# A change to a kernel

A Trainium2 kernel in Tile. Each change is traced through the code before it is run; then its result is given, and at the end why.

## The inputs

From the reference program:

~~~python
D_MODEL = 1024
BATCH = 1
SEQ = 512
DEPTH = 2
N_MIXERS = 2
N_MOBA = (DEPTH + 1) // 2
N_GDN = DEPTH // 2
MOBA_HEAD_DIM = 128
MOBA_HEADS = D_MODEL // MOBA_HEAD_DIM
MOBA_WIDTH = MOBA_HEADS * MOBA_HEAD_DIM
MOBA_BLOCK = 256
MOBA_TOP_K = 3
MOBA_Q_CHUNK = 64
MOBA_IN = 4 * MOBA_WIDTH
GDN_HEAD_DIM = 128
GDN_HEADS = D_MODEL // GDN_HEAD_DIM
GDN_WIDTH = GDN_HEADS * GDN_HEAD_DIM
GDN_CONV = 4
GDN_CHUNK = 64
GDN_IN = 4 * GDN_WIDTH + 2 * GDN_HEADS
DEEPNORM_ALPHA = (2.0 * DEPTH) ** 0.25
DEEPNORM_BETA = (8.0 * DEPTH) ** -0.25
LN_EPS = 1e-5
RMS_EPS = 1e-6
L2_EPS = 1e-6
ADA_INIT_SCALE = 0.1
NEG = -1e30
kernel_name = "hybrid_moba_gdn_adaln_deepnorm"
_drawn_inputs = setup_inputs
def setup_inputs(seed: int = 0) -> dict:
    key = jax.random.key(seed)
    ks = jax.random.split(key, 16)
    f32 = jnp.float32
    x = jax.random.normal(ks[0], (BATCH, SEQ, D_MODEL), f32)
    c = jax.random.normal(ks[1], (BATCH, D_MODEL), f32)
    ada_w = jax.random.normal(ks[2], (DEPTH, D_MODEL, 3 * D_MODEL), f32) * (ADA_INIT_SCALE * D_MODEL ** -0.5)
    ada_base = jnp.concatenate([jnp.zeros((2 * D_MODEL,), f32), jnp.ones((D_MODEL,), f32)])
    ada_b = ada_base[None, :] + 0.01 * jax.random.normal(ks[3], (DEPTH, 3 * D_MODEL), f32)
    ln_g = 1.0 + 0.01 * jax.random.normal(ks[4], (DEPTH, D_MODEL), f32)
    ln_b = 0.01 * jax.random.normal(ks[5], (DEPTH, D_MODEL), f32)
    moba_w_in = jax.random.normal(ks[6], (N_MOBA, D_MODEL, MOBA_IN), f32) * D_MODEL ** -0.5
    moba_w_out = jax.random.normal(ks[7], (N_MOBA, MOBA_WIDTH, D_MODEL), f32) * (MOBA_WIDTH ** -0.5 * DEEPNORM_BETA)
    gdn_w_in = jax.random.normal(ks[8], (N_GDN, D_MODEL, GDN_IN), f32) * D_MODEL ** -0.5
    gdn_conv_w = jax.random.normal(ks[9], (N_GDN, GDN_CONV, 3 * GDN_WIDTH), f32) * GDN_CONV ** -0.5
    gdn_a_log = jnp.log(jax.random.uniform(ks[10], (N_GDN, GDN_HEADS), f32, 1.0, 16.0))
    dt = jnp.exp(jax.random.uniform(ks[11], (N_GDN, GDN_HEADS), f32, math.log(1e-3), math.log(1e-1)))
    gdn_dt_bias = dt + jnp.log(-jnp.expm1(-dt))
    gdn_norm_w = 1.0 + 0.01 * jax.random.normal(ks[12], (N_GDN, GDN_HEAD_DIM), f32)
    gdn_w_out = jax.random.normal(ks[13], (N_GDN, GDN_WIDTH, D_MODEL), f32) * (GDN_WIDTH ** -0.5 * DEEPNORM_BETA)
    return {"x": x, "c": c, "ada_w": ada_w, "ada_b": ada_b, "ln_g": ln_g, "ln_b": ln_b,
            "moba_w_in": moba_w_in, "moba_w_out": moba_w_out,
            "gdn_w_in": gdn_w_in, "gdn_conv_w": gdn_conv_w, "gdn_a_log": gdn_a_log,
            "gdn_dt_bias": gdn_dt_bias, "gdn_norm_w": gdn_norm_w, "gdn_w_out": gdn_w_out}
def setup_inputs(seed=0):
    import zlib
    import numpy as np
    out = dict(_drawn_inputs(seed))
    spreads = {}
    factors = {'ln_g': 11.771, 'ln_b': 11.334, 'gdn_norm_w': 55.826}
    for name, (base, spread) in spreads.items():
        noise = np.random.default_rng([zlib.crc32(name.encode()), seed]).standard_normal(out[name].shape)
        drawn = base * np.exp(spread * noise) if base else spread * noise
        out[name] = __import__('jax').numpy.asarray(drawn.astype(out[name].dtype))
    for name, factor in factors.items():
        out[name] = (out[name] * factor).astype(out[name].dtype)
    return out
~~~

## The kernel

This version passes the check below. Parts that the changes do not touch are left out, as marked.

~~~python
from contextlib import ExitStack
import concourse.bass as bass
import concourse.tile as tile
from concourse import mybir
from concourse.masks import make_identity
from concourse._compat import with_exitstack
F32 = mybir.dt.float32
F32R = mybir.dt.float32r
BF16 = mybir.dt.bfloat16
AF = mybir.ActivationFunctionType
ALU = mybir.AluOpType
AX = mybir.AxisListType
PSUM = bass.MemoryType.PSUM
P = 128
S = 512
D = 1024
H = 8
KT = D // P
ST = S // P
GW = 256
NEG = -1e30
ALPHA = 4.0 ** 0.25
LN_EPS = 1e-5
RMS_EPS = 1e-6
L2_EPS = 1e-6
def flat(ap, dims, offset=0):
    return bass.AP(tensor=ap.tensor, offset=ap.offset + offset, ap=dims)
class Weave:
    LAT = 0.2
    def __init__(self):
        self.busy, self.free, self.marks, self.pieces = {}, {}, {}, []
    def slots(self, name, n):
        self.free[name] = [0.0] * n
    def give(self, name, t):
        self.free[name].append(t)
    def mark(self, name, t):
        self.marks[name] = t
    def add(self, rank, piece):
        p = [rank, len(self.pieces), piece, None]
        at = len(self.pieces)
        while at and self.pieces[at - 1][0] > rank:
            at -= 1
        self.pieces.insert(at, p)
        self._go(p, None)
    def _go(self, p, value):
        try:
            p[3] = p[2].send(value)
        except StopIteration:
            self.pieces.remove(p)
    def _settle(self):
        moved = True
        while moved:
            moved = False
            for p in list(self.pieces):
                kind, *arg = p[3]
                if kind == "slot":
                    f = self.free[arg[0]]
                    if f:
                        f.sort()
                        self._go(p, f.pop(0))
                        moved = True
                elif kind == "wait" and all(a in self.marks for a in arg):
                    self._go(p, max(self.marks[a] for a in arg))
                    moved = True
    def run(self, *until):
        while True:
            self._settle()
            if all(u in self.marks for u in until):
                return
            best, first = None, None
            for p in self.pieces:
                if p[3][0] in ("slot", "wait"):
                    continue
                start = max(self.busy.get(p[3][0], 0.0), p[3][2])
                if best is None or start < first - 1e-6:
                    best, first = p, start
            assert best is not None, [p[3] for p in self.pieces]
            engine, cost, _ = best[3]
            self.busy[engine] = first + cost
            self._go(best, first + cost + self.LAT)
class InOrder:
    def __init__(self, tc, engine):
        self._tc, self._engine = tc, engine
    def __getattr__(self, name):
        f = getattr(self._engine, name)
        def call(*args, **kwargs):
            r = f(*args, **kwargs)
            self._tc.keep_in_program_order(r)
            return r
        return call
def dve(n, ptr=0, fast=False):
    return 0.07 + 0.06 * ptr + n * (0.00052 if fast else 0.00104)
def act(n, ptr=0, acc=0):
    return 0.1 + 0.00083 * n + 0.09 * ptr + 0.1 * acc
def pool(n):
    return 0.1 + 0.00233 * n
@with_exitstack
def trunk(ctx: ExitStack, tc: tile.TileContext, x, c, ada_w, ada_b, ln_g, ln_b, moba_w_in, moba_w_out,
# ... lines 99 to 103 left out
    pl = Weave()
    DLAT = 2.0
    def dma(kb, dep=0.0):
        return "DMA", kb / 360.0, dep
    gp = ctx.enter_context(tc.tile_pool(name="gp", bufs=1))
    hp = ctx.enter_context(tc.tile_pool(name="hp", bufs=1))
    wp = ctx.enter_context(tc.tile_pool(name="wp", bufs=2))
    xp = ctx.enter_context(tc.tile_pool(name="xp", bufs=1))
    sm = ctx.enter_context(tc.tile_pool(name="sm", bufs=4))
    l1 = ctx.enter_context(tc.tile_pool(name="l1", bufs=1))
    ps = ctx.enter_context(tc.tile_pool(name="ps", bufs=2, space=PSUM))
    dr = ctx.enter_context(tc.tile_pool(name="dr", bufs=2, space=bass.MemoryType.DRAM))
    BUFS = {"mm": 3, "s": 2, "t": 2, "o": 1}
    def pst(tag, shape, name):
        return ps.tile(shape, F32, tag=tag, name=name, bufs=BUFS[tag])
    ident = gp.tile([P, P], F32, name="ident")
    make_identity(nc, ident)
    ones = gp.tile([P, P], F32, name="ones")
    ve.memset(ones, 1.0)
    mhalf = gp.tile([P, 1], F32, name="mhalf")
    ve.memset(mhalf, -0.5)
    row_s = ExitStack()
    rows = row_s.enter_context(tc.tile_pool(name="rw", bufs=1)).tile([56, P], F32, name="rows")
# ... lines 127 to 130 left out
    cols = gp.tile([P, 56], F32, name="cols")
    ve.tensor_copy(cols, tp)
    cs = gp.tile([P, 8], F32, name="cs")
    chalf = gp.tile([P, 8], F32, name="chalf")
    se.activation(cs, cols[:, 0:8], AF.Tanh, scale=0.5)
    ve.tensor_scalar_mul(chalf, cols[:, 0:8], 0.5)
    ve.scalar_tensor_tensor(cs, cs, 1.0, chalf, op0=ALU.add, op1=ALU.mult)
    colb = gp.tile([P, 2, 2, 8], F32, name="colb")
    for l in range(2):
        ve.tensor_copy(colb[:, l, 0], cols[:, 8 + 24 * l:16 + 24 * l])
        ve.tensor_scalar_add(colb[:, l, 1], cols[:, 16 + 24 * l:24 + 24 * l], 1.0)
    row_s.close()
    T0 = 5.0
    for e in ("PE", "DVE", "ACT"):
        pl.busy[e] = T0
    pl.busy["POOL"] = 2.0
    pl.busy["DMA"] = 1.0
    hH = hp.tile([P, KT, S], F32R, name="hH")
    hL = hp.tile([P, KT, S], F32R, name="hL")
    xn = xp.tile([P, ST, D], F32, name="xn")
    rcol = {}
    for name, n in (("mm", 0), ("s", 0), ("t", 1), ("o", 0), ("raw", 2), ("wp", 2), ("wx", 2), ("aw", 3), ("wr", 3),
                    ("wrs", 2), ("ht", 2), ("qT", 3), ("kT", 3), ("zT", 3), ("v", 2), ("pr", 2), ("pt", 2),
                    ("og", 1), ("ga", 1), ("ht1", 2), ("pre", 2), ("qc", 4), ("kc", 4), ("vc", 2), ("zs", 1),
                    ("o2", 1), ("ogp", 2)):
        pl.slots(name, n)
    groups = []
    wtile = {}
    def want(name, w, c0, slot, width=GW, r0=0, nk=KT, gate=None):
        groups.append((name, w, c0, slot, width, r0, nk, gate))
    raws = {}
    def fetch():
        for name, w, c0, slot, width, r0, nk, gate in groups:
            for h in range(2):
                t = yield "slot", "raw"
                t = yield dma(512, t)
                hk = nk // 2
                raw = wp.tile([P, 4 * GW], F32, tag="raw", name=f"raw_{name}{h}", bufs=2)
                k0 = r0 + P * hk * h
                sy.dma_start(raw.rearrange("p (k n) -> p k n", n=width),
                             w[k0:k0 + P * hk, c0:c0 + width].rearrange("(k p) n -> p k n", p=P))
                raws[name, h] = raw
                pl.mark(("raw", name, h), t + DLAT)
    def cut():
        for name, w, c0, slot, width, r0, nk, gate in groups:
            t0 = yield "slot", slot
            pool_ = wp if slot == "wp" else l0p["wx"]
            wh = pool_.tile([P, KT * GW], F32R, tag="wh", name=f"wh_{name}", bufs=2)
            wl = pool_.tile([P, KT * GW], F32R, tag="wl", name=f"wl_{name}", bufs=2)
            done = 0.0
            for h in range(2):
                t = yield "wait", ("raw", name, h)
                t = max(t, t0)
                raw = raws.pop((name, h))
                if gate is not None:
                    t = max(t, (yield "wait", ("gate", gate)))
                    hk = nk // 2
                    r3 = raw.rearrange("p (k n) -> p k n", n=width)
                    t = yield "POOL", pool(1024), t
                    ge.tensor_mul(r3, r3, gates[gate][:, None, c0:c0 + width].to_broadcast([P, hk, width]))
                ends = []
                for q in range(2):
                    sl = slice(q * 512, q * 512 + 512)
                    d = slice(1024 * h + q * 512, 1024 * h + q * 512 + 512)
                    e = yield "ACT", act(512), t
                    se.activation(wh[:, d], raw[:, sl], AF.Copy)
                    eng = "POOL" if q and gate is None else "DVE"
                    e = yield eng, (pool if eng == "POOL" else dve)(512), e
                    (ge if eng == "POOL" else ve).tensor_sub(wl[:, d], raw[:, sl], wh[:, d].bitcast(F32))
                    ends.append(e)
                pl.give("raw", max(ends))
                done = max(done, max(ends))
            wtile[name] = [a.rearrange("p (k n) -> p k n", n=width) for a in (wh, wl)]
            pl.mark(("w", name), done)
# ... lines 205 to 212 left out
    order1 = ["q0", "k0", "v0", "q1", "k1", "v1", "z0", "q2", "k2", "v2", "o0", "z1", "q3", "k3", "v3", "o1", "z2",
              "o2", "z3", "o3"]
    for sp_ in order1:
        s, p = sp_[0], int(sp_[1])
# ... lines 217 to 220 left out
    def mm3(o, lh, ll, rh, rl, first, last, **kw):
        te.matmul(o, lh, rh, start=first, stop=False, **kw)
        te.matmul(o, ll, rh, start=False, stop=False, **kw)
        te.matmul(o, lh, rl, start=False, stop=last, **kw)
    def proj_t(o, w, n, s0=0, s1=S, start=True, dep=0.0, **kw):
        wh, wl = w
        for k in range(KT):
            dep = max(dep, hmark.get((k // 2, s1 > 256), 0.0))
            e = yield "PE", 0.648 * (s1 - s0) / 512, dep
            mm3(o, wh[:, k, n * P:(n + 1) * P], wl[:, k, n * P:(n + 1) * P], hH[:, k, s0:s1], hL[:, k, s0:s1],
                start and k == 0, k == KT - 1, **kw)
        return e
    hmark = {}
    def proj_n(o, w, ah, al, st, k0=0, k1=KT, cols=slice(0, GW), kw0=0, dep=0.0, **kw):
        wh, wl = w
        n = cols.stop - cols.start
        for k in range(k0, k1):
            e = yield "PE", 0.648 * n / 512, dep
            mm3(o, ah[:, k, st * P:(st + 1) * P], al[:, k, st * P:(st + 1) * P], wh[:, k - kw0, cols],
                wl[:, k - kw0, cols], k == k0, k == k1 - 1, **kw)
        return e
    scale = P ** -0.5
    l0p = {}
    wx_s, op_s, st_s, at_s = (ExitStack() for _ in range(4))
    with tc.using_default_side("right"):
        l0p["wx"] = wx_s.enter_context(tc.tile_pool(name="wx", bufs=2))
    sp = st_s.enter_context(tc.tile_pool(name="st", bufs=2))
# ... lines 248 to 250 left out
    def first_mod(j):
        t = yield "slot", "aw"
        aw = sp.tile([P, KT, 2, P], F32, name="aw", bufs=3)
# ... lines 254 to 264 left out
        else:
            acc = sp.tile([P, 2, 2, P], F32, name="accj")
# ... lines 267 to 280 left out
        ab = sm.tile([P, 2], F32, name="ab0", bufs=8)
# ... lines 282 to 284 left out
    def first_h(j):
        js = slice(j * P, (j + 1) * P)
        e = yield dma(256)
        sy.dma_start(xn[:, :, js], x[:, js].rearrange("(t p) n -> p t n", p=P))
        e += DLAT
        t = yield "slot", "t"
        e = yield "PE", 0.44, max(e, t)
        xt = pst("t", [P, S], f"xt_ps{j}")
        for t in range(ST):
            te.transpose(xt[:, t * P:(t + 1) * P], xn[:, t, js], ident)
        e = max(e, (yield "wait", ("ab", j)), (yield "slot", "ht"))
        ab = first["ab", j]
        ht = sp.tile([P, S], F32, name="ht")
        e = yield "ACT", act(512, 2), e
        se.activation(ht, xt, AF.Identity, scale=ab[:, 1:2], bias=ab[:, 0:1])
        pl.give("t", e)
        e = yield "ACT", act(512), e
        se.activation(hH[:, j], ht, AF.Copy)
        e = yield "DVE", dve(512), e
        ve.tensor_sub(hL[:, j], ht, hH[:, j].bitcast(F32))
        pl.give("ht", e)
        pl.mark(("h", j), e)
    def first_w(j):
        js = slice(j * P, (j + 1) * P)
        t = yield "slot", "wr"
        wr = sp.tile([P, 3, GW], F32, name="wr", bufs=3)
        e = yield dma(384, t)
        sy.dma_start(wr, W0[js, 0:3 * D].rearrange("p (a b) -> p a b", b=D)[:, :, 0:GW])
        e = max(e + DLAT, (yield "slot", "wrs"))
        wh = sp.tile([P, 3, GW], F32R, name="wrh")
        wl = sp.tile([P, 3, GW], F32R, name="wrl")
        e = yield "ACT", act(768), e
        se.activation(wh, wr, AF.Copy)
        e = yield "POOL", pool(768), e
        ge.tensor_sub(wl, wr, wh.bitcast(F32))
        pl.give("wr", e)
        first["w", j] = wh, wl
        pl.mark(("w0", j), e)
    def first_mm(j):
        dep = yield "wait", ("h", j), ("w0", j)
        wh, wl = first["w", j]
        for n in range(4):
            e = yield "PE", 0.648, dep
            sl = slice((n % 2) * P, (n % 2 + 1) * P)
            mm3(zps[n], wh[:, n // 2, sl], wl[:, n // 2, sl], hH[:, j], hL[:, j], j == 0, j == KT - 1)
        for t in range(ST):
            e = yield "PE", 0.324, dep
            ts_ = slice(t * P, (t + 1) * P)
            mm3(zps[4 + t // 2][:, (t % 2) * GW:(t % 2 + 1) * GW], hH[:, j, ts_], hL[:, j, ts_], wh[:, 2], wl[:, 2],
                j == 0 and t % 2 == 0, j == KT - 1, skip_group_check=True)
        pl.give("wrs", e)
        if j == KT - 1:
            pl.mark("first", e)
    for j in range(KT):
        pl.add(10 + 4 * j, first_mod(j))
        pl.add(11 + 4 * j, first_h(j))
        pl.add(12 + 4 * j, first_w(j))
        pl.add(60 + j, first_mm(j))
    pl.run("first")
    st_s.close()
    pl.give("t", pl.marks["first"])
    at = at_s.enter_context(tc.tile_pool(name="at", bufs=2))
    with tc.using_default_side("right"):
        op = op_s.enter_context(tc.tile_pool(name="op", bufs=1))
    oH = op.tile([P, H, S], F32R, name="oH")
    oL = op.tile([P, H, S], F32R, name="oL")
    ident_bf = at.tile([P, P], BF16, name="ident_bf", bufs=1)
    ge.tensor_copy(ident_bf, ident)
    cmask = at.tile([P, P], BF16, name="cmask", bufs=1)
    ge.memset(cmask, 0.0)
    ge.affine_select(cmask, cmask, pattern=[[-1, P]], compare_op=ALU.is_ge, fill=NEG, base=0, channel_multiplier=1)
    gates = {0: xp.tile([P, D], F32, tag="gate", name="gate0")}
    sy.dma_start(gates[0], flat(ada_b, [[0, P], [1, D]], offset=2 * D))
    rows2 = at.tile([17, P], F32, name="rows2", bufs=1)
    sy.dma_start(rows2[0:8], ln_g[0].rearrange("(a b) -> a b", b=P))
    sy.dma_start(rows2[8:16], ln_b[0].rearrange("(a b) -> a b", b=P))
    sy.dma_start(rows2[16:17], gdn_norm_w)
    cols2 = gp.tile([P, 17], F32, name="cols2")
    g0c = cols2[:, 0:8]
    b0c = cols2[:, 8:16]
    nwh = gp.tile([P, 1], F32, name="nwh")
    def cols_2():
        t = yield "slot", "t"
        e = yield "PE", 0.2, max(t, pl.busy["PE"] + 8.0)
        tp2 = pst("t", [P, 17], "rows2_t")
        te.transpose(tp2, rows2, ident[:17, :17])
        e = yield "DVE", 0.3, e
        ve.tensor_copy(cols2, tp2)
        ve.tensor_scalar_mul(nwh, cols2[:, 16:17], 0.5)
        pl.give("t", e)
        pl.mark("cols2", e)
    tt = {}
    def keep_qk(seg, p, n, o, e, bank):
        e = max(e, (yield "slot", seg + "T"))
        e = yield "ACT", act(512), e
        t = at.tile([P, S], F32, tag=seg + "T", name=f"{seg}T{p}_{n}", bufs=3)
        se.activation(t, o, AF.Copy)
        pl.give(bank, e)
        tt[seg, 2 * p + n] = t
        pl.mark((seg, 2 * p + n), e)
    def keep_v(p, b, o, e, bank):
        if b == 0:
            e = max(e, (yield "slot", "v"))
            tt["v", p] = at.tile([P, ST, GW], F32, name=f"v{p}", tag="v", bufs=2)
        e = yield "ACT", act(512), e
        se.activation(tt["v", p][:, 2 * b:2 * b + 2].rearrange("p a b -> p (a b)"), o, AF.Copy)
        pl.give(bank, e)
        pl.mark(("v", p, b), e)
    def keep_z(p, n, o, e, bank):
        e = max(e, (yield "slot", "zT"))
        e = yield "ACT", act(512), e
        t = at.tile([P, S], F32, tag="zT", name=f"zT{p}_{n}", bufs=3)
        se.activation(t, o, AF.Tanh, scale=0.5)
        e = yield "DVE", dve(512), e
        ve.scalar_tensor_tensor(t, t, 1.0, o, op0=ALU.add, op1=ALU.mult)
        pl.give(bank, e)
        tt["z", 2 * p + n] = t
        pl.mark(("z", 2 * p + n), e)
# ... lines 403 to 421 left out
    def att(hd, i):
# ... lines 423 to 432 left out
        pr = at.tile([P, S], F32, name="pr")
        nm = sm.tile([P, 8], F32, name="nm")
        m, nb, rs, rv = nm[:, 0:1], nm[:, 1:2], nm[:, 2:3], nm[:, 3:4]
        if i < 2:
            e = yield "DVE", dve(n), e
# ... lines 438 to 443 left out
        else:
            vd, pen, rs2, gt = nm[:, 4:5], nm[:, 5:6], nm[:, 6:7], nm[:, 7:8]
            e = yield "DVE", dve(256), e
            ve.reduce_sum(gt, sp_[:, :256], axis=AX.X)
# ... lines 448 to 476 left out
        pt = at.tile([P, S], F32, name="pt")
# ... lines 478 to 488 left out
    def head(hd):
        e = yield "wait", ("q", hd), ("k", hd)
        e = yield "slot", "o"
        tt["o", hd] = pst("o", [P, S], f"o_ps{hd}")
        pl.mark(("o", hd), e)
        e = yield ("wait", ("z", hd)) + tuple(("pv", hd, i) for i in range(ST))
        for s in "qk":
            pl.give(s + "T", e)
        if hd % 2:
            pl.give("v", e)
        e = max(e, (yield "slot", "og"))
        og = at.tile([P, S], F32, name="og", bufs=1)
        e = yield "DVE", dve(512), e
        ve.scalar_tensor_tensor(og, tt["o", hd], 0.5, tt["z", hd], op0=ALU.mult, op1=ALU.mult)
        pl.give("o", e)
        pl.give("zT", e)
        e = yield "ACT", act(512), e
        se.activation(oH[:, hd], og, AF.Copy)
        e = yield "DVE", dve(512), e
        ve.tensor_sub(oL[:, hd], og, oH[:, hd].bitcast(F32))
        pl.give("og", e)
        pl.mark(("og", hd), e)
    gate1_row = dr.tile([1, D], F32, name="gate1_row", bufs=1)
    mod1 = {}
    def mods():
        for layer, seg in ((0, 2), (1, 0), (1, 1), (1, 2)):
            acc = at.tile([P, D], F32, tag="acc", name=f"acc{layer}_{seg}", bufs=1)
            for k in range(KT):
                t = yield "slot", "ga"
                e = yield dma(512, t)
                r = at.tile([P, D], F32, tag="ga", name=f"ga{layer}_{seg}_{k}", bufs=1)
# ... lines 520 to 530 left out
            if seg < 2:
# ... lines 532 to 537 left out
                mod1[seg] = gp.tile([P, 8], F32, name=f"mod1_{seg}")
# ... lines 539 to 541 left out
            if layer:
                t = yield "slot", "ga"
                e = max(e, (yield dma(4, t)) + DLAT)
                row = at.tile([P, D], F32, name="gate1r", tag="ga", bufs=1)
# ... lines 546 to 559 left out
                pl.give("mm", e)
            if layer:
                e = yield dma(4, e)
                sy.dma_start(gate1_row, row[0:1])
                pl.mark("gate1_row", e + DLAT)
            else:
                pl.mark(("gate", 0), e)
        e = max(e, (yield "wait", "cols2"))
        e = yield "DVE", 0.3, e
        A1 = gp.tile([P, 8], F32, name="A1")
        B1 = gp.tile([P, 8], F32, name="B1")
        ve.tensor_mul(A1, mod1[1], g0c)
        ve.tensor_mul(B1, mod1[1], b0c)
        ve.tensor_add(B1, B1, mod1[0])
        rcol["A"], rcol["B"] = A1, B1
        pl.mark("mods", e)
    e0 = pl.marks["first"]
    for n in range(4):
        pl.add(20, keep_qk("qk"[n // 2], 0, n % 2, zps[n], e0, "mm" if n < 3 else "s"))
    for b in range(2):
        pl.add(20, keep_v(0, b, zps[4 + b], e0, "s" if b == 0 else "o"))
    pl.add(45, cols_2())
    pl.add(58, fetch())
    pl.add(59, cut())
    for hd in range(H):
        pl.add(20 + hd, head(hd))
        for i in range(ST):
            pl.add(20 + hd, att(hd, i))
    pl.add(70, mods())
    pl.add(100, proj0())
    def evac(o, st, g2, name, first_, e):
        gs = slice(g2 * 512, g2 * 512 + 512)
        e = yield "DVE", dve(512), e
        if first_:
            ve.scalar_tensor_tensor(xn[:, st, gs], xn[:, st, gs], ALPHA, o, op0=ALU.mult, op1=ALU.add)
        else:
            ve.tensor_add(xn[:, st, gs], xn[:, st, gs], o)
        pl.give("mm", e)
        pl.mark((name, st, g2), e)
    def norm_stats(st, names):
        stt = sm.tile([P, 2, 6], F32, name="lnst")
        for q in range(2):
            e = yield ("wait",) + tuple((n, st, q) for n in names)
            e = yield "DVE", dve(512), e
            ve.bn_stats(stt[:, q], xn[:, st, q * 512:(q + 1) * 512])
        e = yield "DVE", 0.3, e
        mv = sm.tile([P, 2], F32, name="lnmv")
        ve.bn_aggr(mv, stt.rearrange("p a b -> p (a b)"))
        vr = sm.tile([P, 2], F32, name="lnve")
        ve.tensor_scalar_add(vr[:, 0:1], mv[:, 1:2], LN_EPS)
        e = yield "POOL", 0.3, e
        ge.tensor_tensor(vr[:, 1:2], vr[:, 0:1], mhalf, op=ALU.pow)
        return mv[:, 0:1], vr[:, 1:2], e
    def norm0(st, names):
        mu, rstd, e = yield from norm_stats(st, names)
        for q in range(2):
            qs = slice(q * 512, q * 512 + 512)
            e = yield "DVE", dve(512, 2, True), e - 0.2 * q
            ve.tensor_scalar(xn[:, st, qs], xn[:, st, qs], mu, rstd, op0=ALU.subtract, op1=ALU.mult)
        pl.mark(("xn", st), e)
    def mod_t(hf, k2):
# ... lines 621 to 629 left out
        ht = s1p["s1"].tile([P, 2, 256], F32, name="ht1", bufs=2)
# ... lines 631 to 654 left out
    def out0():
        def bank(st, g2, k0, k1, name, first_, dep):
            dep = max(dep, (yield "slot", "mm"))
            o = pst("mm", [P, 2, GW], f"y0_ps{st}_{g2}_{k0}")
            for g in range(2):
                e = yield from proj_n(o[:, g], ws[2 * g2 + g], oH, oL, st, k0, k1, dep=dep)
            pl.add(30, evac(o.rearrange("p a b -> p (a b)"), st, g2, name, first_, e))
            return e
        ws = {}
        dep = yield ("wait",) + ogs
# ... lines 665 to 680 left out
    pl.add(101, out0())
    pl.run(("og", 7), "mods", "gate1_row")
    at_s.close()
    s1_s = ExitStack()
    s1 = s1p["s1"] = s1_s.enter_context(tc.tile_pool(name="s1", bufs=1))
    for st in range(ST):
# ... lines 687 to 690 left out
    dram = dr.tile([32, P], F32, name="gcd", bufs=1)
    crow = s1.tile([96, P], F32, name="crow")
    cw = l1.tile([P, 4, 24], F32, name="cw")
    wab = s1.tile([P, KT, 16], F32, name="wab")
    wabh = s1.tile([P, KT * 16 + P - 16], F32R, name="wabh")
    wabl = s1.tile([P, KT * 16 + P - 16], F32R, name="wabl")
    dtb = s1.tile([P, 2, 8], F32, name="dtb")
    g0r = s1.tile([P, D], F32, name="g0r")
    b0r = s1.tile([P, D], F32, name="b0r")
    umat = s1.tile([P, P], F32, name="umat")
    expA = l1.tile([P, 8], F32, name="expA")
    masks = {}
    def prep():
# ... lines 704 to 732 left out
        blk = l1.tile([P, P], F32, name="blk")
# ... lines 734 to 740 left out
        for b in (16, 32):
            m = l1.tile([P, 64], F32, name=f"low{b}")
# ... lines 743 to 753 left out
        blk64 = l1.tile([P, 64], F32, name="blk64")
        ve.tensor_add(blk64, blk[:, 0:64], blk[:, 64:128])
        id64 = l1.tile([P, 64], F32, name="id64")
        ve.tensor_add(id64, ident[:, 0:64], ident[:, 64:128])
        d16 = l1.tile([P, 16], F32, name="d16")
# ... lines 759 to 761 left out
    def residual():
# ... lines 763 to 769 left out
        gates[1] = xp.tile([P, D], F32, tag="gate", name="gate1")
# ... lines 771 to 776 left out
        for st in range(ST):
            e = yield "wait", ("hT", st // 2, 0), ("hT", st // 2, 1), ("hT", st // 2, 2), ("hT", st // 2, 3)
            e = max(e, eg)
            for q in range(2):
# ... lines 781 to 784 left out
                ge.tensor_add(xn[:, st, qs], xn[:, st, qs], b0r[:, qs])
        pl.mark("x1", e)
    def dt_(name):
        return l1.tile([P, ST, 8], F32, name=name)
    def b8(ap):
        return ap[:, None, :].to_broadcast([P, ST, 8])
    dec = {n: dt_(n) for n in ("beta", "eg", "egl", "edec", "ngc")}
    def decays(abp, e):
        xa, ea, za, zz, sp_, eb, gc, g_, bge, glb = (s1.tile([P, ST, 8], F32, name=n) for n in (
            "xa", "ea", "za", "zz", "spl", "eb", "gc", "g_", "bge", "glb"))
        beta = dec["beta"]
        e = max(e, (yield "slot", "ht1"))
        abt = s1.tile([P, S], F32, name="abT", tag="ht1", bufs=2)
# ... lines 798 to 830 left out
        e1 = e
# ... lines 832 to 843 left out
        ve.tensor_copy(gc.rearrange("p a b -> p (a b)"), gcp)
        ve.tensor_scalar_mul(dec["ngc"], gc, -1.0)
        pl.give("t", e)
        t = yield "slot", "t"
        e1 = yield "ACT", 0.15, e
        se.activation(dec["eg"], gc, AF.Exp)
        e = yield "PE", 0.11, max(t, e)
        gtp = pst("t", [32, P], "gct_ps")
        te.transpose(gtp, gc.rearrange("p a b -> p (a b)"), ident)
        e = yield "DVE", 0.2, e
        gct = s1.tile([32, P], F32, name="gct")
# ... lines 855 to 861 left out
        e1 = yield "ACT", 0.15, e + DLAT
        se.activation(dec["egl"], glb, AF.Exp)
        e = yield "DVE", 0.1, e + DLAT
        ve.tensor_sub(dec["edec"], glb, gc)
        e = yield "ACT", 0.15, e
        se.activation(dec["edec"], dec["edec"], AF.Exp)
        pl.mark("dec", max(e, e1))
    cv = {}
    def conv(seg, p, n, o, e, bank):
        s = "qkv"[seg]
        ti = 8 * seg + 2 * p + n
        e = max(e, (yield "slot", "pre"), (yield "wait", "cw"), (yield "wait", "gd"))
        gd = l1p["gd"]
        w_ = lambda tap: cw[:, tap, ti:ti + 1]
        e = yield "ACT", act(512, 1), e
        pre = gd.tile([P, S], F32, name="pre", bufs=2)
# ... lines 878 to 884 left out
        t = gd.tile([P, S], F32, tag=s + "c", name=f"{s}c{2 * p + n}", bufs=2 if s == "v" else 4)
# ... lines 886 to 890 left out
        pl.mark((s + "c", 2 * p + n), e)
    l1p = {}
    def keep_zs(p, b, o, e):
        if b == 0:
            e = max(e, (yield "slot", "zs"))
            cv["zs", p] = l1p["gd"].tile([P, ST, GW], F32, name=f"zs{p}", tag="zs", bufs=1)
        zv = cv["zs", p][:, 2 * b:2 * b + 2]
        e = yield "ACT", act(512), e
        se.activation(zv, o, AF.Tanh, scale=0.5)
        e = yield "DVE", dve(512), e
        ve.scalar_tensor_tensor(zv, zv, 1.0, o, op0=ALU.add, op1=ALU.mult)
        pl.give("mm", e)
        pl.mark(("zs", p, b), e)
    def proj1():
# ... lines 905 to 911 left out
        def half(hf):
            for n in range(4):
                for k2 in range(4):
                    yield "wait", ("hT", hf, k2)
                e = yield from proj_t(ps2[n][0][:, hf * 256:hf * 256 + 256], w2[n // 2], n % 2, hf * 256,
                                      hf * 256 + 256, start=hf == 0, skip_group_check=True)
                if hf:
                    pl.add(40, conv(n // 2, 0, n % 2, ps2[n][0], e, ps2[n][1]))
                    if n % 2:
                        pl.give("wp", e)
# ... lines 922 to 931 left out
        for sp_ in order1[2:]:
            s, p = sp_[0], int(sp_[1])
            dep = yield "wait", ("w", "1" + sp_)
            if s == "o":
                dep = max(dep, (yield "wait", "x1"))
                for st in range(ST):
                    dep = max(dep, (yield "wait", ("ogT", p, st)))
                    for g2 in range(2):
# ... lines 940 to 944 left out
                        pl.add(42, evac(o, st, g2, f"y{p}", False, e))
                pl.give("ogp", e)
            else:
                w = wtile.pop("1" + sp_)
# ... lines 949 to 958 left out
                        pl.add(41, conv("qkv".index(s), p, n, o, e, "mm"))
            pl.give("wp", e)
    pl.add(50, prep())
    pl.add(80, residual())
    pl.add(102, proj1())
    pl.run("out0", ("y" "a", 3, 0), ("ya", 3, 1))
    op_s.close()
    wx_s.close()
    with tc.using_default_side("right"):
        gd = l1p["gd"] = ctx.enter_context(tc.tile_pool(name="gd", bufs=1))
    pl.mark("gd", 0.0)
    junk = gd.tile([P, P], F32, name="junk")
    def ts(t):
        return slice(t * P, (t + 1) * P)
    def b8_64(ap):
        return ap[:, None, :].to_broadcast([P, 8, 64])
    def halves(full):
        return [full[64 * b:64 * b + 64, :, :, 64 * b:64 * b + 64] for b in range(2)]
    def v8(t):
        return t.rearrange("p h t c -> p (h t) c")
    fac = {}
    def f4(p, name, shape=None, tag=None):
        return gd.tile(shape or [P, 2, ST, P], F32, name=f"{name}_{p}", tag=tag or name, bufs=1)
    def s4(p, name, n=ST):
        return gd.tile([P, n, 2], F32, name=f"{name}_{p}", tag=name, bufs=2)
    def cmarks(p, s):
        return ("wait",) + tuple((s + "c", 2 * p + h) for h in range(2))
    def decay_f(p):
        e = yield "wait", "gcd", "dec", *(() if p == 0 else (("lev", p - 1),))
        F = fac[p, "F"] = f4(p, "FX", tag="FX")
        e1 = yield dma(512, e)
        for h in range(2):
            sy.dma_start(F[:, h], flat(dram, [[0, P], [8 * P, ST], [1, P]], offset=(2 * p + h) * P))
        e = e1 + DLAT
        for h in range(2):
            for t in range(ST):
                e2 = yield "ACT", act(128, 1), e
                se.activation(F[:, h, t], F[:, h, t], AF.Abs, bias=dec["ngc"][:, t, 2 * p + h:2 * p + h + 1])
            e2 = yield "ACT", act(512), e2 - 0.2
            se.activation(F[:, h], F[:, h], AF.Exp, scale=-1.0)
        pl.mark(("F", p), e2)
    def prev(p):
        return ("rec", p - 1) if p else "dec"
    def inverse(p):
        hs = slice(2 * p, 2 * p + 2)
        yield "wait", "dec", "masks"
        dep = yield cmarks(p, "k")
        dep = max(dep, (yield "wait", prev(p)))
        kc = [cv["k", 2 * p + h] for h in range(2)]
        ssk, rk, bk2, rb, sc1 = (s4(p, n) for n in ("ssk", "rk", "bk2", "rb", "sc1"))
        kd = f4(p, "kd")
        ends = []
        for h in range(2):
            e = max(dep, (yield "slot", "t"))
            e = yield "PE", 0.44, e
            ktp = pst("t", [P, ST, P], f"kt_ps{p}_{h}")
            for t in range(ST):
                te.transpose(ktp[:, t], kc[h][:, ts(t)], ident)
            e0 = e
            for t in range(ST):
                e = yield "ACT", act(128, 0, 1), e0
                se.activation(junk, ktp[:, t], AF.Square, accum_out=ssk[:, t, h:h + 1])
            ends.append(e)
            for t in range(ST):
                e = yield "ACT", act(128, 1), e0
                se.activation(kd[:, h, t], ktp[:, t], AF.Copy, scale=dec["edec"][:, t, 2 * p + h:2 * p + h + 1])
            pl.give("t", e)
        e = yield "DVE", 0.08, max(ends)
        ve.tensor_scalar_add(ssk, ssk, L2_EPS)
        e = yield "POOL", 1.6, e
        ge.tensor_tensor(rk, ssk, mhalf[:, 0:1, None].to_broadcast([P, ST, 2]), op=ALU.pow)
        e = yield "DVE", 0.5, e
        ve.tensor_mul(rb, rk, dec["beta"][:, :, hs])
        ve.tensor_mul(bk2, rb, rk)
        ve.scalar_tensor_tensor(sc1, bk2, -1.0, dec["eg"][:, :, hs], op0=ALU.mult, op1=ALU.mult)
        fac[p, "rb"], fac[p, "sc1"], fac[p, "kd"] = rb, sc1, kd
        pl.mark(("rb", p), e)
        L = f4(p, "L")
        for h in range(2):
            e1 = yield "slot", "s"
            e1 = yield "PE", 0.88, max(e1, dep)
            gk = pst("s", [P, ST, P], f"gk_ps{p}_{h}")
            for t in range(ST):
                te.matmul(gk[:, t], kc[h][:, ts(t)], kc[h][:, ts(t)], start=True, stop=True)
            e1 = max(e, e1, (yield "wait", ("F", p)))
            F = fac[p, "F"]
            for t in range(ST):
                e1 = yield "DVE", dve(128, 1), e1 - 0.2
                ve.scalar_tensor_tensor(L[:, h, t], gk[:, t], bk2[:, t, h:h + 1], F[:, h, t], op0=ALU.mult,
                                        op1=ALU.mult)
            pl.give("s", e1)
        fac[p, "L"] = L
        pl.mark(("L", p), e1)
        e = yield "POOL", pool(1024), e1
        Lm = f4(p, "Lm", tag="UT")
        ge.tensor_mul(v8(Lm), v8(L), masks["blk"][:, None, :].to_broadcast([P, 8, P]))
        e = yield "DVE", dve(1024), e
        Lc = f4(p, "Lc", [P, 8, 16])
        ve.reduce_sum(Lc, v8(Lm).rearrange("p t (b j) -> p t j b", j=16), axis=AX.X)
        e = yield dma(64, e)
        lcd = dr.tile([P, P], F32, name="lcd")
        sy.dma_start(lcd, Lc.rearrange("p t j -> p (t j)"))
        e = yield dma(1024, e + DLAT)
        Lr = f4(p, "Lr", [P, 16, 8, 16], tag="UT")
        sy.dma_start(Lr.rearrange("p a t j -> p (a t j)"), flat(lcd, [[2048, 8], [0, 16], [1, 2048]]))
        e += DLAT
        u16 = f4(p, "u16", [P, 8, 16])
        ut = f4(p, "ut", [P, 8, 16])
        e1 = yield "DVE", 0.2, 0.0
# ... lines 1068 to 1076 left out
        UT = f4(p, "UT", [P, 2, 8, 64])
        U, T = UT[:, 0], UT[:, 1]
# ... lines 1079 to 1083 left out
        ve.transpose(T.rearrange("p t c -> p (t c)"), U.rearrange("p t c -> p (t c)"))
        e = yield "wait", ("Lb", p), ("aq", p)
        Lb = fac[p, "Lb"]
        X = f4(p, "X", [P, 8, 64], tag="FX")
        Uf = f4(p, "Uf")
        fac[p, "Uf"] = Uf
        yield "POOL", 0.3, 0.0
        ge.memset(Uf[64:128, :, :, 0:64], 0.0)
        def diag(o, lhs, rhs, bs=(0, 1)):
            for i in range(8):
                for b in bs:
                    pp = slice(64 * b, 64 * b + 64)
                    te.matmul(o[pp, i], lhs(i, b), rhs(i, b), start=True, stop=True)
        for b in (16, 32):
# ... lines 1098 to 1120 left out
            else:
                et = yield "PE", 0.9, e
                tps = pst("s", [64, 8, 64], f"T_ps{p}_{b}")
                diag(tps, lambda i, q: X[0:64, i], lambda i, q: T[0:64, i], (0,))
                d0, d1 = halves(Uf)
                src = [ups[64 * q:64 * q + 64].rearrange("p (h t) c -> p h t c", h=2) for q in range(2)]
                eU = yield "ACT", act(512), eu
                se.activation(d1, src[1], AF.Copy)
                e2 = yield "DVE", dve(512), eu
                ve.tensor_copy(d0, src[0])
                pl.give("t", max(eU, e2))
                eT = yield "ACT", act(512), et
                se.activation(T[0:64], tps, AF.Copy)
                pl.give("s", eT)
            e = 0.0
        L8, U8 = v8(L), v8(Uf)
        e = max(eU, (yield "slot", "s"))
        e = yield "PE", 0.9, e
# ... lines 1139 to 1147 left out
        for i in range(8):
            te.matmul(ups[:, i], T[0:64, i], X[0:64, i], start=True, stop=True)
        pl.mark(("lev", p), e)
        e = yield "DVE", dve(512), e
        ve.tensor_copy(U8[0:64, :, 64:128], ups)
        pl.give("t", e)
        pl.mark(("inv", p), e)
    def inner(p):
        e = yield "wait", ("L", p)
        Lb = fac[p, "Lb"] = {b: f4(p, f"Lb{b}", [P, 2, ST, 64]) for b in (16, 32)}
        e += 2.5
        for b in (16, 32):
            for half, src in enumerate(halves(fac[p, "L"])):
                pp = slice(64 * half, 64 * half + 64)
                e1 = yield "POOL", pool(512), e
                ge.tensor_mul(v8(Lb[b])[pp], v8(src), masks["low"][b][pp, None, :].to_broadcast([64, 8, 64]))
        pl.mark(("Lb", p), e1)
    def queries(p):
        dep = yield cmarks(p, "q")
        dep = max(dep, (yield cmarks(p, "k")), (yield "wait", prev(p)))
        qc, kc = ([cv[s, 2 * p + h] for h in range(2)] for s in "qk")
        aq = fac[p, "aq"] = f4(p, "aq")
        for h in range(2):
            e = max(dep, (yield "wait", ("F", p)))
# ... lines 1172 to 1176 left out
            e = yield "DVE", dve(512), e
            ve.tensor_mul(aq[:, h], gq, fac[p, "F"][:, h])
            pl.give("s", e)
            e = yield "POOL", 0.7, e
            ge.affine_select(aq[:, h], aq[:, h], pattern=[[0, ST], [1, P]], compare_op=ALU.is_ge, fill=0.0,
                             base=0, channel_multiplier=-1)
        pl.mark(("aq", p), e)
        ssq, rq = s4(p, "ssq"), s4(p, "rq")
        for h in range(2):
# ... lines 1186 to 1200 left out
    def values(p):
        dep = yield cmarks(p, "v")
        dep = max(dep, (yield "wait", ("rb", p)), (yield "wait", prev(p)))
        vb = fac[p, "vb"] = f4(p, "vb")
        for h in range(2):
            e = max(dep, (yield "slot", "t"))
# ... lines 1207 to 1211 left out
            for t in range(ST):
                e1 = yield "ACT", act(128, 1), e
                se.activation(vb[:, h, t], vtp[:, t], AF.Copy, scale=fac[p, "rb"][:, t, h:h + 1])
            pl.give("t", e1)
        pl.mark(("vb", p), e1)
    def recur(p):
        e = yield "wait", ("inv", p), ("aq", p), ("vb", p)
        e = max(e, (yield "slot", "o2"))
        aq, vb, Uf, kd, sc1 = (fac[p, n] for n in ("aq", "vb", "Uf", "kd", "sc1"))
        qc, kc = ([cv[s, 2 * p + h] for h in range(2)] for s in "qk")
        o2 = cv["o2", p] = gd.tile([P, ST, 2, P], F32, name=f"o2_{p}", tag="o2", bufs=1)
        St, eS = None, e
        for t in range(ST):
            r, er = vb[:, :, t], eS
            if t:
                e = max(eS, (yield "slot", "s"))
# ... lines 1228 to 1234 left out
                r = gd.tile([P, 2, P], F32, name="r")
                e += 0.44
                er = yield "DVE", 2 * dve(128, 1), e
                for h in range(2):
                    ve.scalar_tensor_tensor(r[:, h], kq[:, 0, h], sc1[:, t, h:h + 1], vb[:, h, t], op0=ALU.mult,
                                            op1=ALU.add)
                o1 = gd.tile([P, 2, P], F32, name="o1")
                e1 = yield "ACT", 2 * act(128, 1), e
                for h in range(2):
                    se.activation(o1[:, h], kq[:, 1, h], AF.Copy, scale=dec["eg"][:, t, 2 * p + h:2 * p + h + 1])
                pl.give("s", max(e1, er))
            e = max(er, (yield "slot", "o"))
            e = yield "PE", 0.44, e
            yp = pst("o", [P, 2, P], f"y_ps{p}_{t}")
            for h in range(2):
                te.matmul(yp[:, h], Uf[:, h, t], r[:, h], start=True, stop=True)
            e = yield "ACT", act(256), e
            y = gd.tile([P, 2, P], F32, name="y")
# ... lines 1253 to 1257 left out
            if t < ST - 1:
                for h in range(2):
                    te.matmul(os_[:, 1, h], kd[:, h, t], y[:, h], start=True, stop=True)
            for h in range(2):
                te.matmul(os_[:, 0, h], aq[:, h, t], y[:, h], start=True, stop=True)
            if t < ST - 1:
                eS = yield "DVE", 2 * dve(128, 1), e
                Sn = gd.tile([P, 2, P], F32, name=f"St{p}_{t}", tag="St", bufs=2)
                if t:
                    for h in range(2):
                        ve.scalar_tensor_tensor(Sn[:, h], St[:, h], dec["egl"][:, t, 2 * p + h:2 * p + h + 1],
                                                os_[:, 1, h], op0=ALU.mult, op1=ALU.add)
                else:
                    ve.tensor_copy(Sn, os_[:, 1])
                St = Sn
            e = yield "DVE", dve(256), e
            if t:
                ve.tensor_add(o2[:, t], os_[:, 0], o1)
            else:
                ve.tensor_copy(o2[:, t], os_[:, 0])
            pl.give("t", e)
            pl.mark(("o2", p, t), e)
        for s in "qk":
            for h in range(2):
                pl.give(s + "c", e)
        pl.mark(("rec", p), e)
    def gated(p, tl):
        n, t0 = len(tl), tl[0]
        sl = slice(t0, t0 + n)
        e = yield "wait", ("rq", p), *(("o2", p, t) for t in tl)
        if t0 == 0:
            e = max(e, (yield "slot", "ogp"))
            cv["og", p] = [gd.tile([P, 2, S], F32R, name=f"og{q}_{p}", tag=f"og{q}", bufs=2) for q in "hl"]
        else:
            yield "wait", ("ogs", p)
        pl.mark(("ogs", p), e)
        o2, rq = cv["o2", p], fac[p, "rq"]
        ss2, rms, rqs = (gd.tile([P, n, 2], F32, name=f"{nm}_{p}_{t0}", tag=f"{nm}{n}", bufs=2)
                         for nm in ("ss2", "rms", "rqs"))
        for i, t in enumerate(tl):
            for h in range(2):
                e1 = yield "ACT", act(128, 0, 1), e
                se.activation(junk, o2[:, t, h], AF.Square, accum_out=ss2[:, i, h:h + 1])
        e1 = yield "DVE", 0.6, e1
        ve.tensor_scalar_mul(rqs, rq[:, sl], P ** -0.5)
        ve.tensor_mul(ss2, ss2, rqs)
        ve.tensor_mul(ss2, ss2, rqs)
        ve.tensor_scalar(ss2, ss2, 1.0 / P, RMS_EPS, op0=ALU.mult, op1=ALU.add)
        e1 = yield "POOL", 0.2 * 2 * n, e1
        ge.tensor_tensor(rms, ss2, mhalf[:, 0:1, None].to_broadcast([P, n, 2]), op=ALU.pow)
        e1 = yield "DVE", 0.1, e1
        ve.tensor_mul(rms, rms, rqs)
        e1 = max(e1, (yield "wait", ("zs", p, 0), ("zs", p, 1)))
        zs = cv["zs", p]
        for h in range(2):
            e2 = max(e1, (yield "slot", "t"))
            tps = pst("t", [P, n, P], f"og_ps{p}_{h}_{t0}")
            for i, t in enumerate(tl):
                e2 = yield "DVE", dve(128, 1), e1
                ogn = gd.tile([P, P], F32, name="ogn", bufs=2)
                ve.scalar_tensor_tensor(ogn, o2[:, t, h], rms[:, i, h:h + 1], zs[:, t, h * P:(h + 1) * P],
                                        op0=ALU.mult, op1=ALU.mult)
                e2 = yield "PE", 0.11, e2
                te.transpose(tps[:, i], ogn, ident)
            hi, lo = (a[:, h, t0 * P:(t0 + n) * P] for a in cv["og", p])
            src = tps.rearrange("p a b -> p (a b)")
            e2 = yield "ACT", act(128 * n, 1), e2
            se.activation(hi, src, AF.Copy, scale=nwh)
            e2 = yield "DVE", dve(128 * n, 1), e2
            ve.scalar_tensor_tensor(lo, src, nwh, hi.bitcast(F32), op0=ALU.mult, op1=ALU.subtract)
            pl.give("t", e2)
        for t in tl:
            pl.mark(("ogT", p, t), e2)
        if tl[-1] == ST - 1:
            pl.give("zs", e1)
            pl.give("o2", e1)
    NP = H // 2
    for p in range(NP):
        pl.add(28, decay_f(p))
        pl.add(20, inverse(p))
        pl.add(21, inner(p))
        pl.add(29, queries(p))
        pl.add(30, values(p))
        pl.add(15, recur(p))
        for tl in ([range(ST)] if p < NP - 1 else [range(t, t + 1) for t in range(ST)]):
            pl.add(25, gated(p, tl))
    fin = {}
    def finish(st):
        mu, rstd, e = yield from norm_stats(st, (f"y{NP - 1}",))
        e1 = yield "DVE", 0.1, e
        nb = sm.tile([P, 1], F32, name="nb")
        ve.scalar_tensor_tensor(nb, mu, -1.0, rstd, op0=ALU.mult, op1=ALU.mult)
        f = gd.tile([P, D], F32, name=f"fin{st}", tag=("kd", "vb", "Uf", "L")[st], bufs=1)
        for q in range(2):
            qs = slice(q * 512, q * 512 + 512)
            e = yield "ACT", act(512, 2), e1
            se.activation(f[:, qs], xn[:, st, qs], AF.Identity, scale=rstd, bias=nb)
            e = yield "DVE", dve(512), e
            ve.tensor_mul(f[:, qs], f[:, qs], fin["g"][:, qs])
            if q:
                e = yield "DVE", dve(512), e
            else:
                e = yield "POOL", pool(512), e
            (ve if q else ge).tensor_add(f[:, qs], f[:, qs], fin["b"][:, qs])
            e = yield dma(256, e)
            sy.dma_start(out[ts(st), qs], f[:, qs])
        pl.mark(("out", st), e)
    def finish_rows():
        t = yield "wait", ("rec", NP - 1)
        for n, src, tag in (("g", ln_g, "aq"), ("b", ln_b, "FX")):
            fin[n] = gd.tile([P, D], F32, name=f"{n}1r", tag=tag, bufs=1)
            yield dma(512, t)
            sy.dma_start(fin[n], flat(src, [[0, P], [1, D]], offset=D))
        for st in range(ST):
            pl.add(31 + st, finish(st))
    pl.add(30, finish_rows())
    pl.run(*(("out", st) for st in range(ST)))
    s1_s.close()
_INS = ['x', 'c', 'ada_w', 'ada_b', 'ln_g', 'ln_b', 'moba_w_in', 'moba_w_out', 'gdn_w_in', 'gdn_conv_w', 'gdn_a_log',
        'gdn_dt_bias', 'gdn_norm_w', 'gdn_w_out']
_OUTS = [((1, 512, 1024), 'float32')]
def kernel(**inputs):
    import numpy as _np
    import concourse.bacc as _bacc
    import concourse.tile as _tile
    from concourse import mybir as _mybir
    from concourse.bass_utils import run_bass_kernel_spmd as _run
    nc = _bacc.Bacc("TRN2", target_bir_lowering=False, num_devices=1)
    arrays, args = {}, []
    for name in _INS:
        a = _np.ascontiguousarray(inputs[name])
        arrays[f"in_{name}_dram"] = a
        args.append(nc.dram_tensor(f"in_{name}_dram", a.shape, _mybir.dt.from_np(a.dtype), kind="ExternalInput").ap())
    for i, (shape, dtype) in enumerate(_OUTS):
        dt = _mybir.dt.from_np(_np.dtype(dtype))
        args.append(nc.dram_tensor(f"out_{i}_dram", shape, dt, kind="ExternalOutput").ap())
    with _tile.TileContext(nc) as tc:
        trunk(tc, *args)
    r = _run(nc, [arrays], core_ids=[0])
    return r.results[0]["out_0_dram"]
~~~

## The check

Each version is built for the chip and then run in the instruction-level simulator with its race detector on. The run must end, and the outputs must be finite and agree with the reference within bounds. A version can fail by a data race, a semaphore race, a deadlock, NaN or inf, wrong values, a read of memory that it has not written, or a refusal by the build. The simulator fills memory that was never written with NaN and refuses most reads of bytes that still belong to an earlier tile. Tile gives a tile its slot at its first write; tiles of one tag take their slots in the order in which the code first writes them, while other ready work may be reordered; a deadlock over slots is found when the kernel is built.

## Change 1, to the kernel above

~~~diff
--- before.py
+++ after.py
@@ -152,7 +152,7 @@
     for name, n in (("mm", 0), ("s", 0), ("t", 1), ("o", 0), ("raw", 2), ("wp", 2), ("wx", 2), ("aw", 3), ("wr", 3),
                     ("wrs", 2), ("ht", 2), ("qT", 3), ("kT", 3), ("zT", 3), ("v", 2), ("pr", 2), ("pt", 2),
                     ("og", 1), ("ga", 1), ("ht1", 2), ("pre", 2), ("qc", 4), ("kc", 4), ("vc", 2), ("zs", 1),
-                    ("o2", 1), ("ogp", 2)):
+                    ("o2", 1), ("ogp", 2), ("ogn", 2)):
         pl.slots(name, n)
     groups = []
     wtile = {}
@@ -340,6 +340,8 @@
         pl.add(11 + 4 * j, first_h(j))
         pl.add(12 + 4 * j, first_w(j))
         pl.add(60 + j, first_mm(j))
+    pl.add(90, fetch())
+    pl.add(91, cut())
     pl.run("first")
     st_s.close()
     pl.give("t", pl.marks["first"])
@@ -579,8 +581,6 @@
     for b in range(2):
         pl.add(20, keep_v(0, b, zps[4 + b], e0, "s" if b == 0 else "o"))
     pl.add(45, cols_2())
-    pl.add(58, fetch())
-    pl.add(59, cut())
     for hd in range(H):
         pl.add(20 + hd, head(hd))
         for i in range(ST):
@@ -978,7 +978,8 @@
         return t.rearrange("p h t c -> p (h t) c")
     fac = {}
     def f4(p, name, shape=None, tag=None):
-        return gd.tile(shape or [P, 2, ST, P], F32, name=f"{name}_{p}", tag=tag or name, bufs=1)
+        pool_ = l1p["fx"] if p % 2 and name in ("kd", "aq", "vb", "Uf") else gd
+        return pool_.tile(shape or [P, 2, ST, P], F32, name=f"{name}_{p}", tag=tag or name, bufs=1)
     def s4(p, name, n=ST):
         return gd.tile([P, n, 2], F32, name=f"{name}_{p}", tag=name, bufs=2)
     def cmarks(p, s):
@@ -998,7 +999,7 @@
             se.activation(F[:, h], F[:, h], AF.Exp, scale=-1.0)
         pl.mark(("F", p), e2)
     def prev(p):
-        return ("rec", p - 1) if p else "dec"
+        return ("rec", p - 2) if p > 1 else ("dec", "fx")[p]
     def inverse(p):
         hs = slice(2 * p, 2 * p + 2)
         yield "wait", "dec", "masks"
@@ -1033,6 +1034,7 @@
         ve.scalar_tensor_tensor(sc1, bk2, -1.0, dec["eg"][:, :, hs], op0=ALU.mult, op1=ALU.mult)
         fac[p, "rb"], fac[p, "sc1"], fac[p, "kd"] = rb, sc1, kd
         pl.mark(("rb", p), e)
+        lev = (yield "wait", ("lev", p - 1)) if p else 0.0
         L = f4(p, "L")
         for h in range(2):
             e1 = yield "slot", "s"
@@ -1040,7 +1042,7 @@
             gk = pst("s", [P, ST, P], f"gk_ps{p}_{h}")
             for t in range(ST):
                 te.matmul(gk[:, t], kc[h][:, ts(t)], kc[h][:, ts(t)], start=True, stop=True)
-            e1 = max(e, e1, (yield "wait", ("F", p)))
+            e1 = max(e, e1, (yield "wait", ("F", p)), lev)
             F = fac[p, "F"]
             for t in range(ST):
                 e1 = yield "DVE", dve(128, 1), e1 - 0.2
@@ -1292,7 +1294,7 @@
             yield "wait", ("ogs", p)
         pl.mark(("ogs", p), e)
         o2, rq = cv["o2", p], fac[p, "rq"]
-        ss2, rms, rqs = (gd.tile([P, n, 2], F32, name=f"{nm}_{p}_{t0}", tag=f"{nm}{n}", bufs=2)
+        ss2, rms, rqs = (gd.tile([P, n, 2], F32, name=f"{nm}_{p}_{t0}", tag=f"{nm}{n}", bufs=4 if n == 1 else 2)
                          for nm in ("ss2", "rms", "rqs"))
         for i, t in enumerate(tl):
             for h in range(2):
@@ -1313,12 +1315,14 @@
             e2 = max(e1, (yield "slot", "t"))
             tps = pst("t", [P, n, P], f"og_ps{p}_{h}_{t0}")
             for i, t in enumerate(tl):
+                e1 = max(e1, (yield "slot", "ogn"))
                 e2 = yield "DVE", dve(128, 1), e1
                 ogn = gd.tile([P, P], F32, name="ogn", bufs=2)
                 ve.scalar_tensor_tensor(ogn, o2[:, t, h], rms[:, i, h:h + 1], zs[:, t, h * P:(h + 1) * P],
                                         op0=ALU.mult, op1=ALU.mult)
                 e2 = yield "PE", 0.11, e2
                 te.transpose(tps[:, i], ogn, ident)
+                pl.give("ogn", e2)
             hi, lo = (a[:, h, t0 * P:(t0 + n) * P] for a in cv["og", p])
             src = tps.rearrange("p a b -> p (a b)")
             e2 = yield "ACT", act(128 * n, 1), e2
@@ -1341,6 +1345,10 @@
         pl.add(15, recur(p))
         for tl in ([range(ST)] if p < NP - 1 else [range(t, t + 1) for t in range(ST)]):
             pl.add(25, gated(p, tl))
+    pl.run("x1", "dec")
+    s1_s.close()
+    l1p["fx"] = ctx.enter_context(tc.tile_pool(name="fx", bufs=1))
+    pl.mark("fx", 0.0)
     fin = {}
     def finish(st):
         mu, rstd, e = yield from norm_stats(st, (f"y{NP - 1}",))
@@ -1372,7 +1380,6 @@
             pl.add(31 + st, finish(st))
     pl.add(30, finish_rows())
     pl.run(*(("out", st) for st in range(ST)))
-    s1_s.close()
 _INS = ['x', 'c', 'ada_w', 'ada_b', 'ln_g', 'ln_b', 'moba_w_in', 'moba_w_out', 'gdn_w_in', 'gdn_conv_w', 'gdn_a_log',
         'gdn_dt_bias', 'gdn_norm_w', 'gdn_w_out']
 _OUTS = [((1, 512, 1024), 'float32')]
~~~

### Trace

1. Hunks in order.
- Weave gains slot name "ogn" with 2 entries.
- `fetch()` and `cut()` are added at ranks 90 and 91 before `pl.run("first")`; touches tags raw, wh, wl in `wp` and `l0p["wx"]`.
- The old adds at ranks 58 and 59 go.
- `f4` puts kd, aq, vb, Uf of odd p into the new pool `l1p["fx"]`.
- `prev(p)` becomes "dec", "fx", ("rec",0), ("rec",1) for p = 0..3.
- `inverse` waits for ("lev", p-1) before `L = f4(p, "L")` and folds it into `e1`.
- ss2, rms, rqs get 4 buffers when n == 1.
- `gated` takes and gives the "ogn" slot around each ogn tile.
- `pl.run("x1", "dec")`, `s1_s.close()`, pool fx opened, mark "fx"; the late `s1_s.close()` goes.

2. What Weave orders. Its marks and slots decide only the order in which instructions are traced; Tile derives semaphores from the traced accesses. The faults to look for are therefore a Python lookup before its assignment, a stall at `assert best is not None`, a slot cycle, a closed pool, or space.

3. Early fetch and cut. `groups` is filled by the `want` calls and the `order1` loop, which stand above the new adds; their bodies are left out. `cut` reads `l0p["wx"]`, assigned before `sp` is opened. Are `gates` and mark ("gate", 0) needed early? `gates[gate]` is read only after `yield "wait", ("gate", gate)`, and `mods` sets that mark after `gates` exists. During `pl.run("first")`, fetch loads two raws, cut splits them and gives "raw" back. With 2 "wp" and 2 "wx" slots and no giver running yet, cut fills at most four groups, blocks on "slot", and fetch blocks two raws later. Blocked pieces are skipped in `run`, and "first" depends on none of them. Pools `wp`, `wx` and `st` are all open at that point already, so the space is unchanged. raw is written in full by one DMA (4·256 fp32) before `wh`/`wl` read it.

4. Closing s1 early. Which s1 tiles are used after "x1" and "dec"? `residual` uses g0r, b0r and marks "x1" after its last add, having waited on all ("hT", hf, k2), so `mod_t` and its ht1 tiles are traced by then, provided the mark ends `mod_t` (left out). In `decays`, "dec" is marked after the last reads of gc and glb; gct, wabh, wabl and abT come earlier. The results live in l1 (`dt_`) and `dram` in dr. The printed masks (blk, low16, low32, blk64, id64, d16) and cw are l1 tiles. `prep` is left out; its s1 tiles crow, umat, dtb, wab feed cw and `decays`. Pool order: s1 was opened last on the left side, `op` and `wx` closed on the right, gd opened on the right. Closing s1 and opening fx on the left keeps each side last-in first-out.

5. Who touches `l1p["fx"]` before it exists? `pl.add` runs each piece to its first yield only. `inverse(1)` calls `f4(p, "kd")` after `wait prev(1)` = "fx"; `queries(1)` and `values(1)` call f4 after the same wait; Uf comes later in `inverse`. "fx" is marked after the assignment. p = 3 waits for ("rec", 1), later still. `decay_f` uses name "FX", which is not in the tuple. Can `pl.run("x1","dec")` stall? `proj1` holds its own wait on "x1" only at "o0", and `residual` depends on hT marks, not on p = 1 pieces.

6. Space. fx holds four tags of 2·4·128·4 = 4096 bytes, 16 KiB per partition. s1 held g0r and b0r (8192), ht1 2·2048 (4096), wabh and wabl 2·240·4 (1920), crow, wab, umat, gct (2048), dtb 64, ten [P,4,8] tiles (1280): 17600 bytes. s1 and gd were already open together, so fx at 16384 fits where s1 was. gd grows by three tags with two more 8-byte buffers, at most 192 bytes after padding. The full total cannot be formed from the printed lines.

7. Single-buffer `f4` tags in gd shared by successive p: FX (F and X), L, UT (Lm, Lr, UT), Lc, u16, ut, Lb16, Lb32.
- F(p) waits ("lev", p-1), unchanged. Readers of F(p) are the L products and `ve.tensor_mul(aq[:, h], gq, ...)`; X(p) is created after `wait ("Lb", p), ("aq", p)`.
- L(p): the readers of L(p-1) are Lm, `inner` and the matmuls on `L8`, all traced before `pl.mark(("lev", p))`. The new wait puts L(p) behind them.
- Lm(p) takes tag UT after ("L", p); the last readers of T(p-1) are `te.matmul(ups[:, i], T[0:64, i], X[0:64, i])`, just before "lev".
- Lb(p) follows ("L", p); Lb(p-1) is read in the `for b in (16, 32)` loop before "lev".
Each allocation is thus traced after every reader of its predecessor, for p = 1, 2 and 3 alike.

8. Tags by parity. kd(2), aq(2), vb(2) wait ("rec", 0); kd(3) and the rest wait ("rec", 1), each in the same pool as the tile it replaces. `recur` is their last printed reader. s4 tags have bufs=2: sc1(p-2) is read in `recur(p-2)`, rb(p-2) in `values(p-2)`, both before ("rec", p-2). rq(p) needs the slot of rq(p-2), read by `gated(p-2)`. In `order1`, "z0" precedes "q2" and "z1" precedes "q3", and `keep_zs` does not gate the reading of rq, which happens before `wait ("zs", ...)`. A late `gated(0)` would only delay rq(2), whose release depends on rq(0) and o2(0), both complete in trace by ("rec", 0). The allocation of rq sits in `queries`, whose writes are left out.

9. Overlapping recurrences. `recur(p)` takes "o2" (1 slot), returned at the end of `gated(p-1)`, so r, o1, y, St stay serial. Does `inverse(p)` hold a PSUM slot across the new wait? Both "t" slots are given back in the ktp loop before it, and "s" is taken after it. Slots qc, kc (4) and "vc" still cap how far conv runs ahead.

10. finish tiles. `fin0..3` use gd tags kd, vb, Uf, L; the rows use aq and FX. In gd those now last held p = 2 tiles (kd, vb, Uf, aq) or p = 3 tiles (L, X), all read before ("rec", 3), which `finish_rows` waits on. Each is 4096 bytes, equal to [P, D] fp32.

11. ogn and ss2. For p = 3 four `gated` pieces interleave; four buffers give each its own ss2, rms, rqs. A piece takes "t", then "ogn", runs DVE and PE steps, and gives "ogn" without asking for any other slot, so 2 entries match `bufs=2` and no cycle forms.

12. Weighing. No printed line gives a certain fault. The possible ones, in order met: space at the opening of fx, a left-out s1 use after the close, a slot cycle from the looser `prev`. The riskiest new access is the write of L(p) while `inverse(p-1)` still reads L; `lev = (yield "wait", ("lev", p - 1))` closes it. The forecast is a pass.

Verdict before the run: it passes the check (chance of passing: 62 in 100).

### Result

The version passed the check.

## Why change 1 passed

A near version deadlocked:

~~~text
DeadlockException: Deadlock detected!
Tile rms_3_2_6779 (needed by I-6814, InstTensorTensor from kernel.py::87) is waiting for a slot of tag 'rms1' of pool 'gd' (bufs=2); all of that tag's slots are held by rms_3_0_6632, rms_3_1_6702.
If the tiles on a line above must be live at the same time, raise bufs= for their tag or give some of them another tag.
  line 1399, in kernel: with _tile.TileContext(nc) as tc:
~~~

From that version to this one:

~~~diff
--- before.py
+++ after.py
@@ -153,5 +153,5 @@
                     ("wrs", 2), ("ht", 2), ("qT", 3), ("kT", 3), ("zT", 3), ("v", 2), ("pr", 2), ("pt", 2),
                     ("og", 1), ("ga", 1), ("ht1", 2), ("pre", 2), ("qc", 4), ("kc", 4), ("vc", 2), ("zs", 1),
-                    ("o2", 1), ("ogp", 2)):
+                    ("o2", 1), ("ogp", 2), ("ogn", 2)):
         pl.slots(name, n)
     groups = []
@@ -1295,5 +1295,5 @@
         pl.mark(("ogs", p), e)
         o2, rq = cv["o2", p], fac[p, "rq"]
-        ss2, rms, rqs = (gd.tile([P, n, 2], F32, name=f"{nm}_{p}_{t0}", tag=f"{nm}{n}", bufs=2)
+        ss2, rms, rqs = (gd.tile([P, n, 2], F32, name=f"{nm}_{p}_{t0}", tag=f"{nm}{n}", bufs=4 if n == 1 else 2)
                          for nm in ("ss2", "rms", "rqs"))
         for i, t in enumerate(tl):
@@ -1316,4 +1316,5 @@
             tps = pst("t", [P, n, P], f"og_ps{p}_{h}_{t0}")
             for i, t in enumerate(tl):
+                e1 = max(e1, (yield "slot", "ogn"))
                 e2 = yield "DVE", dve(128, 1), e1
                 ogn = gd.tile([P, P], F32, name="ogn", bufs=2)
@@ -1322,4 +1323,5 @@
                 e2 = yield "PE", 0.11, e2
                 te.transpose(tps[:, i], ogn, ident)
+                pl.give("ogn", e2)
             hi, lo = (a[:, h, t0 * P:(t0 + n) * P] for a in cv["og", p])
             src = tps.rearrange("p a b -> p (a b)")
~~~

The change escapes the near version's deadlock because tag 'rms1' now has a slot for every tile of it that can be live at once. The rule comes from the message: a tile waits for a slot of its tag, and the build reports a deadlock when all `bufs` slots are held by tiles that must be live at the same time as the waiting one.

The tightest place is `gated` for p = 3, where `[range(t, t + 1) for t in range(ST)]` makes four pieces with n == 1. Each writes `rms` on GpSimd before `yield "wait", ("zs", p, 0), ("zs", p, 1)` and reads it last in the `ogn` products after that wait. No Weave slot counts these tiles, so up to four can be live. With `bufs=2` the near version left `rms_3_2_6779` waiting for tag 'rms1', held by `rms_3_0_6632` and `rms_3_1_6702`. The message does not name the rest of the cycle; likely `ve.tensor_mul(rms, rms, rqs)` of the third piece stood ahead of the earlier pieces' `ogn` products on VectorE. `bufs=4 if n == 1 else 2` gives each piece its own slot.

`bufs=2` also stands in the passing kernel. No printed line protected it there; likely the traced order kept at most two live. The near version had no second fault in its message; either fix alone is not run.

On a chip. No chip run of this version is shown, and a pass in the simulator leaves that open.

The trace in hindsight. The forecast was right. Step 11 decided it: four interleaved `gated` pieces for p = 3, four buffers each for ss2, rms and rqs. Step 8 claims too much about rq: `recur` waits for ("inv", p), ("aq", p) and ("vb", p) but not ("rq", p), so ("rec", 0) does not show that rq(0) is traced. Nor do the printed lines show that a late `gated(0)` would only delay rq(2), since a slot wait traced ahead of the reader that frees the slot can deadlock, as 'rms1' did. Step 12 ranked L(p) as the riskiest access and did not name tag 'rms1', where the near version deadlocked. The recount of step 6 holds: 8192 + 4096 + 1920 + 2048 + 64 + 1280 = 17600 against 16384. The result settles, for the build and the simulator, the doubts on space for fx, s1 uses after the close and a slot cycle from `prev`. Steps 3, 4, 7 and 8 rested partly on left-out lines (the `want` calls, `mod_t`, `prep`, the matmuls on `L8`, `queries`).

To carry over. When a change reorders how interleaved pieces are traced, count for each pool tag with no planner slot how many tiles can be written before the first is last read, above all across a wait, and compare that count with the tag's `bufs`.
